# A change to a kernel

A Trainium2 kernel in Tile for eight cores. Each change is traced through the code before it is run; then its result is given, and at the end why.

## The inputs

From the reference program:

~~~python
D_MODEL = 1024
BATCH = 1
SEQ = 2048
DEPTH = 1
HEAD_DIM = 64
FOX_HEADS = 8
DIFF_HEADS = 4
FOX_WIDTH = FOX_HEADS * HEAD_DIM
DIFF_WIDTH = DIFF_HEADS * 2 * HEAD_DIM
MIX_WIDTH = FOX_WIDTH + DIFF_WIDTH
IN_WIDTH = 3 * FOX_WIDTH + FOX_HEADS + 3 * DIFF_WIDTH
D_FF = ((8 * D_MODEL // 3 + 255) // 256) * 256
BLOCK_Q = 128
EPS = 1e-6
kernel_name = "fox_diffattn_hybrid_adaln"
_drawn_inputs = setup_float32
def setup_float32(seed: int = 0) -> dict:
    key = jax.random.key(0)
    ks = jax.random.split(key, 20)
    f32 = jnp.float32
    nrm = lambda k, shape, s: jax.random.normal(k, shape, f32) * s
    d = D_MODEL
    return {
        "x": nrm(ks[0], (BATCH, SEQ, d), 1.0),
        "c": nrm(ks[1], (BATCH, d), 1.0),
        "ln1_g": 1.0 + nrm(ks[2], (DEPTH, d), 0.02),
        "ln2_g": 1.0 + nrm(ks[3], (DEPTH, d), 0.02),
        "w_ada": nrm(ks[4], (DEPTH, d, 6 * d), 0.5 * d ** -0.5),
        "b_ada": nrm(ks[5], (DEPTH, 6 * d), 0.02),
        "w_in": nrm(ks[6], (DEPTH, d, IN_WIDTH), d ** -0.5),
        "b_f": 1.5 + nrm(ks[7], (DEPTH, FOX_HEADS), 0.1),
        "fox_qk_g": 1.0 + nrm(ks[8], (DEPTH, 2, HEAD_DIM), 0.02),
        "diff_qk_g": 1.0 + nrm(ks[9], (DEPTH, 2, HEAD_DIM), 0.02),
        "diff_lam": nrm(ks[10], (DEPTH, 4, HEAD_DIM), 0.1),
        "diff_norm_g": 1.0 + nrm(ks[11], (DEPTH, 2 * HEAD_DIM), 0.02),
        "w_out": nrm(ks[12], (DEPTH, MIX_WIDTH, d), MIX_WIDTH ** -0.5),
        "w_gate": nrm(ks[13], (DEPTH, d, D_FF), d ** -0.5),
        "w_up": nrm(ks[14], (DEPTH, d, D_FF), d ** -0.5),
        "w_down": nrm(ks[15], (DEPTH, D_FF, d), D_FF ** -0.5),
    }
def setup_float32(seed=0):
    import zlib
    import numpy as np
    out = dict(_drawn_inputs(seed))
    spreads = {}
    factors = {'ln1_g': 8.0,
     'ln2_g': 8.0,
     'b_f': 8.0,
     'fox_qk_g': 8.0,
     'diff_qk_g': 8.0,
     'diff_lam': 3.723,
     'diff_norm_g': 26.131}
    for name, (base, spread) in spreads.items():
        noise = np.random.default_rng([zlib.crc32(name.encode()), seed]).standard_normal(out[name].shape)
        drawn = base * np.exp(spread * noise) if base else spread * noise
        out[name] = __import__('jax').numpy.asarray(drawn.astype(out[name].dtype))
    for name, factor in factors.items():
        out[name] = (out[name] * factor).astype(out[name].dtype)
    return out
def setup_inputs():
    return {k: jnp.asarray(v).astype(jnp.bfloat16) for k, v in setup_float32(0).items()}
~~~

## The kernel

This version passes the check below.

~~~python
import contextlib
import numpy as np
import concourse.bass as bass
import concourse.tile as tile
from concourse import mybir
from concourse.libnrt import (
    ArmIdentity,
    crosses_d2d,
    dma_engine_bitmask_d2d,
    dma_engine_full_bitmask,
)
AF = mybir.ActivationFunctionType
ALU = mybir.AluOpType
AX = mybir.AxisListType
BF = mybir.dt.bfloat16
FH = mybir.dt.float16
F32 = mybir.dt.float32
PSUM = bass.MemoryType.PSUM
ALL = [list(range(8))]
D = 1024
S = 2048
NF = 22
EPS = 1e-6
SC = 64.0
NEG = -1.0e30
NARM = 512
ROOT = {}
for _k in range(NARM):
    _a = ArmIdentity(_k, n=NARM)
    if _a.logical % 8 == 0:
        ROOT[(_k // 128, _a.logical)] = _a.pa
def link(src, dst):
    return dma_engine_bitmask_d2d() if crosses_d2d(src.pnc, dst.pnc) else dma_engine_full_bitmask()
def input_shard_spec():
    return {}
def kernel(tc, ins, outs):
    nc = tc.nc
    out = outs[0]
    pid = nc.sync.partition_id()
    slopes = np.array([2.0 ** (-2.0 * (r // 2 + 1)) for r in range(8)])
    pidx = np.arange(128)
    tab = np.zeros((8, 128, 18), np.float32)
    for r in range(8):
        for t in range(16):
            tab[r, :, t] = slopes[r] / SC * (128 * t + pidx)
        tab[r, :, 16] = 1.0 if r % 2 == 0 else 0.0
        tab[r, :, 17] = 0.0 if r % 2 == 0 else 1.0
    tabd = nc.inline_tensor(tab, name="percore")
    cst = np.zeros((128, 4, 128), np.float32)
    cst[:, 0] = np.eye(128)
    cst[:, 1] = pidx[:, None] <= pidx[None, :]
    cst[:, 2] = np.where(pidx[:, None] <= pidx[None, :], 0.0, NEG)
    cst[:, 3] = np.where(pidx[None, :] <= pidx[:, None], 0.0, NEG)
    cstd = nc.inline_tensor(cst, name="consts")
    with (
        tc.tile_pool(name="perm", bufs=1) as perm,
        tc.tile_pool(name="psum", bufs=1, space=PSUM) as pp,
        tc.tile_pool(name="dram", bufs=1, space=bass.MemoryType.DRAM) as dram,
    ):
        csf = perm.tile([128, 2, 128], F32, name="csf")
        idf = csf[:, 0, :]
        trif = csf[:, 1, :]
        idb = perm.tile([128, 128], BF, name="idb")
        idh = perm.tile([128, 128], FH, name="idh")
        onesf = perm.tile([128, 128], F32, name="onesf")
        onesb = perm.tile([128, 128], BF, name="onesb")
        pc = perm.tile([128, 18], F32, name="pc")
        nc.vector.memset(onesf[:], 1.0)
        nc.vector.memset(onesb[:], 1.0)
        gate = [perm.tile([128, 6, 2816], BF, name="gateA"), None]
        wout = perm.tile([128, 8, D], BF, name="wout", tag="wo")
        recv = [perm.tile([128, 8, 192], BF, name=f"recv{g}") for g in range(2)]
        xown = [perm.tile([128, D], BF, name="xo0"), None]
        acc = perm.tile([128, 4, 512], BF, name="acc", tag="x21")
        x23 = perm.tile([128, 2, D], BF, name="x23", tag="x20")
        x2 = [None, None]
        sb = perm.tile([128, 2, 512], BF, name="sb", tag="xo1")
        nsb = [0]
        g1b = perm.tile([128, D], BF, name="g1b")
        g2b = perm.tile([128, D], BF, name="g2b")
        mod48 = perm.tile([128, 48], F32, name="mod48")
        r16 = perm.tile([128, 16], F32, name="r16")
        a1 = perm.tile([128, 8], F32, name="a1")
        a2 = perm.tile([128, 8], F32, name="a2")
        vecT = perm.tile([128, 65], F32, name="vecT")
        small = perm.tile([128, 64], F32, name="small")
        modrow = perm.tile([4, 128], F32, name="modrow")
        modrow2 = perm.tile([4, 128], F32, name="modrow2")
        gdn = perm.tile([128, 1], F32, name="gdn")
        mhalf = perm.tile([128, 1], F32, name="mhalf")
        nc.vector.memset(mhalf[:], -0.5)
        epsc = perm.tile([128, 1], F32, name="epsc")
        nc.vector.memset(epsc[:], EPS)
        def rstd_ln(dst, ssq, n):
            nc.scalar.activation(dst, ssq, AF.Ln, bias=epsc[:], scale=1.0 / n)
            nc.scalar.activation(dst, dst, AF.Exp, scale=-0.5)
        def rstd_of(dst, ssq, n):
            nc.gpsimd.tensor_scalar(dst, ssq, 1.0 / n, EPS, ALU.mult, ALU.add)
            nc.gpsimd.tensor_tensor(dst, dst, mhalf[:, 0:1].to_broadcast(list(dst.shape)) if len(dst.shape) == 2 else mhalf[:, 0:1].unsqueeze(2).to_broadcast(list(dst.shape)), ALU.pow)
        nc.scalar.preload_act_table_set("natural_log_exp_and_others")
        attp = tc.tile_pool(name="attp", bufs=1)
        att = attp.__enter__()
        earlyp = tc.tile_pool(name="early", bufs=1, side="right")
        early = earlyp.__enter__()
        x0 = ins["x"][0]
        vecc = early.tile([8, 128], BF, name="vecc")
        vec = early.tile([128, 128], BF, name="vec")
        modrecv = early.tile([4, 8, 128], F32, name="modrecv", tag="u", bufs=2)
        modrecv2 = att.tile([4, 8, 128], F32, name="modrecv2")
        cmask = att.tile([128, 512], BF, name="cmask")
        maskT = att.tile([128, 128], BF, name="maskT")
        nc.scalar.dma_start(csf[:], cstd[:, 0:2, :])
        nc.scalar.dma_start(vecc[:], ins["c"][0].rearrange("(a b) -> a b", b=128))
        wada = early.tile([128, 8, 256], BF, name="wada", tag="u", bufs=2)
        wsrc = ins["w_ada"][0].rearrange("(k p) n -> p k n", p=128)
        nc.sync.dma_start(wada[:], wsrc[:, :, bass.ds(pid * 256, 256)])
        nc.scalar.dma_start(vec[0:8, :], ins["ln1_g"][0].rearrange("(a b) -> a b", b=128))
        nc.scalar.dma_start(vec[16:64, :], ins["b_ada"][0].rearrange("(a b) -> a b", b=128))
        nc.scalar.dma_start(vec[8:16, :], ins["ln2_g"][0].rearrange("(a b) -> a b", b=128))
        nc.scalar.dma_start(vec[64:65, :], ins["diff_norm_g"][0].unsqueeze(0))
        xn = []
        first = []
        def early_load(dst, src):
            d = nc.sync.dma_start(dst, src, allow_slow_non_contiguous=True)
            n = 3 if len(first) < 6 else 6
            if len(first) >= n:
                tc.add_manual_dep(d.ins, first[-n].ins.name,
                                  mybir.DependencyInfo(mybir.DependencyClass.Sync, mybir.DependencyReason.DATA),
                                  reason="few of the first loads in flight, so that the exchange does not queue behind them")
            first.append(d)
        def loadx(t):
            xt = early.tile([128, D], BF, name=f"xn{t}", tag="xn", bufs=2)
            early_load(xt[:], x0[128 * t:128 * t + 128, :])
            xn.append(xt)
        loadx(0)
        wraw = early.tile([128, 8, 449], BF, name="wraw")
        w0 = ins["w_in"][0].rearrange("(k p) n -> p k n", p=128)
        xst = early.tile([128, 2, D], BF, name="xst", tag="stg1")
        for i, (dst, n, off) in enumerate(((0, 64, pid * 64), (64, 64, pid * 64 + 512), (128, 64, pid * 64 + 1544),
                                           (192, 64, pid * 64 + 2056), (256, 1, pid + 1536), (257, 64, pid * 64 + 1024),
                                           (321, 128, (pid // 2) * 128 + 2568))):
            early_load(wraw[:, :, dst:dst + n], w0[:, :, bass.ds(off, n)])
            if i == 0:
                early_load(xst[:], x0[bass.ds(pid * 256, 256), :].rearrange("(q p) d -> p q d", p=128))
            if i == 2:
                loadx(1)
        for t in (2, 3):
            early_load(x23[:, t - 2, :], x0[128 * t:128 * t + 128, :])
            xn.append(x23[:, t - 2, :])
        bfb = early.tile([128, 1], BF, name="bfb")
        nc.sync.dma_start(bfb[:], ins["b_f"][:, bass.ds(pid, 1)].to_broadcast([128, 1]), allow_slow_non_contiguous=True)
        nc.sync.dma_start(pc[:], tabd[bass.ds(pid, 1), :, :].rearrange("a p c -> (a p) c"))
        gqt = early.tile([4, 64], BF, name="gqt")
        nc.sync.dma_start(gqt[0:2, :], ins["fox_qk_g"][0])
        nc.sync.dma_start(gqt[2:4, :], ins["diff_qk_g"][0])
        lamb = early.tile([128, 4, 64], BF, name="lamb")
        nc.sync.dma_start(lamb[:], ins["diff_lam"][:].to_broadcast([128, 4, 64]))
        csl = early.tile([128, 2, 128], F32, name="csl", tag="sq", bufs=2)
        nc.sync.dma_start(csl[:], cstd[:, 2:4, :])
        nc.vector.tensor_copy(idb[:], idf)
        sel = att.tile([4, 4, 128], BF, name="sel")
        nc.vector.tensor_copy(sel[:], csf[0:4, 0, 0:4].unsqueeze(2).to_broadcast([4, 4, 128]))
        bada4 = att.tile([4, 4, 128], BF, name="bada4")
        for i, off in ((0, 2048), (2, 5120)):
            nc.sync.dma_start(bada4[:, i:i + 2, :], ins["b_ada"][0][off:off + 1024].rearrange("(r j f) -> j r f", r=2, j=4))
        nc.vector.tensor_copy(idh[:], idf)
        xT0 = perm.tile([128, 8, 512], BF, name="xT0", tag="gB")
        xTa = [early.tile([128, 8, D], FH, name=f"xTa{j}") for j in range(2)]
        xTl = early.tile([128, 2, D], FH, name="xTl")
        def xtrans(t):
            ps = pp.tile([128, 8, 128], BF, name="psx", tag="s2", bufs=2)
            for k in range(8):
                nc.tensor.transpose(ps[:, k, :], xn[t][:, 128 * k:128 * k + 128], idb[:])
            if t % 2 == 1:
                nc.scalar.copy(xT0[:, :, 128 * t:128 * t + 128], ps[:])
            else:
                nc.vector.tensor_copy(xT0[:, :, 128 * t:128 * t + 128], ps[:])
        def share(j):
            ps = pp.tile([128, D], FH, name="psxl", tag="s2", bufs=2)
            for k in range(8):
                nc.tensor.transpose(ps[:, 128 * k:128 * k + 128], xsn[:, j, 128 * k:128 * k + 128], idh[:])
            if j == 0:
                nc.scalar.copy(xTl[:, j, :], ps[:])
            else:
                nc.vector.tensor_copy(xTl[:, j, :], ps[:])
        def share_send():
            with tc.collective(replica_groups=ALL, shared_outs=[xTa[0][:], xTa[1][:]], sems=2) as cc:
                incs = [cc.remote_dma_broadcast_einops(xTa[j][:], xTl[:, j, :], remote_sem=cc.sems[j], repeat="R p f -> S p R f") for j in range(2)]
                for j in range(2):
                    cc.wait_inc(cc.sems[j], incs[j], acquire=[xTa[j][:]])
        psc = pp.tile([128, 8], BF, name="psc", tag="tp")
        nc.tensor.transpose(psc[:], vecc[:], idb[0:8, 0:8])
        cT = small[:, 24:32]
        nc.vector.tensor_copy(cT, psc[:])
        nc.vector.tensor_scalar(small[:, 0:8], cT, -1.0, 80.0, ALU.mult, ALU.min)
        nc.scalar.activation(small[:, 0:8], small[:, 0:8], AF.Exp)
        nc.vector.tensor_scalar(small[:, 0:8], small[:, 0:8], 1.0, None, ALU.add)
        nc.vector.reciprocal(small[:, 8:16], small[:, 0:8])
        condh = perm.tile([128, 8], FH, name="condh")
        nc.vector.tensor_tensor(condh[:], cT, small[:, 8:16], ALU.mult)
        psm = pp.tile([128, 8], F32, name="psm", tag="u")
        for j in range(2):
            for k in range(8):
                nc.tensor.matmul(psm[:, j:j + 1], wada[:, k, 128 * j:128 * j + 128], condh[:, k:k + 1],
                                 start=(k == 0), stop=(k == 7))
        pay = perm.tile([128, 4], F32, name="pay")
        nc.vector.tensor_copy(pay[:, 0:2], psm[:, 0:2])
        psr = pp.tile([2, 128], F32, name="psr", tag="tp")
        nc.tensor.transpose(psr[:], pay[:, 0:2], idf)
        nc.vector.tensor_copy(modrow[0:2, :], psr[:])
        with tc.collective(replica_groups=ALL, shared_outs=[modrecv[0:2, :, :]], sems=1) as cc:
            inc = cc.remote_dma_broadcast_einops(modrecv[0:2, :, :], modrow[0:2, :], remote_sem=cc.sems[0], repeat="R p f -> S p R f")
            cc.wait_inc(cc.sems[0], inc, acquire=[modrecv[0:2, :, :]])
        ss = small[:, 16:20]
        so = small[:, 20:22]
        def stat(x, dst, on_act):
            if on_act:
                nc.scalar.activation(acc[:, 2:4, :].rearrange("p a b -> p (a b)"), x, AF.Square, accum_out=dst)
            else:
                nc.vector.tensor_tensor_reduce(acc[:, 0:2, :].rearrange("p a b -> p (a b)"), x, x, 1.0, 0.0, ALU.mult, ALU.add, dst)
        xsn = early.tile([128, 2, D], FH, name="xsn", tag="stg0")
        xtrans(0)
        for j in range(2):
            stat(xst[:, j, :], so[:, j:j + 1], j == 0)
        rstd_ln(pay[:, 2:4], so, D)
        for j in range(2):
            nc.vector.tensor_scalar(xsn[:, j, :], xst[:, j, :], pay[:, 2 + j:3 + j], None, ALU.mult)
        psv = pp.tile([128, 80], BF, name="psv", tag="tp")
        nc.tensor.transpose(psv[:, 0:65], vec[0:65, :], idb[0:65, 0:65])
        nc.vector.tensor_copy(vecT[:], psv[:, 0:65])
        psb = pp.tile([128, 8, 2], F32, name="psb", tag="tp")
        for r in range(8):
            nc.tensor.transpose(psb[:, r, :], modrecv[0:2, r, :], csf[0:2, 0, 0:2])
        nc.vector.tensor_tensor(mod48[:, 0:16].rearrange("p (r j) -> p r j", j=2), psb[:],
                                vecT[:, 16:32].rearrange("p (r j) -> p r j", j=2), ALU.add)
        nc.vector.scalar_tensor_tensor(a1[:], mod48[:, 8:16], 1.0, vecT[:, 0:8], ALU.add, ALU.mult)
        shb = early.tile([128, 8, 128], FH, name="shb")
        nc.vector.tensor_copy(shb[:], mod48[:, 0:8].unsqueeze(2).to_broadcast([128, 8, 128]))
        for j in range(2):
            share(j)
        share_send()
        wp = early.tile([128, 8, 449], FH, name="wp", tag="wp")
        for k in range(8):
            nc.vector.tensor_scalar(wp[:, k, :], wraw[:, k, :], a1[:, k:k + 1], None, ALU.mult)
        xtrans(1)
        for t in range(2):
            stat(xn[t][:], ss[:, t:t + 1], t == 0)
        rstd_ln(r16[:, 0:2], ss[:, 0:2], D)
        flow = []
        def load(dst, src):
            d = nc.sync.dma_start(dst, src)
            if len(flow) >= 2:
                tc.add_manual_dep(d.ins, flow[-2].ins.name,
                                  mybir.DependencyInfo(mybir.DependencyClass.Sync, mybir.DependencyReason.DATA),
                                  reason="at most two weight loads in flight, so that exchanges do not queue behind them")
            flow.append(d)
        xv = x0.rearrange("(g p s) d -> g s p d", g=2, s=8)
        for g in range(1):
            load(xown[g][:], xv[g][bass.ds(pid, 1), :, :].rearrange("s p d -> (s p) d"))
        wosrc = ins["w_out"][0].rearrange("(k p) n -> p k n", p=128)
        for k in range(0, 8, 2):
            load(wout[:, k:k + 2, :], wosrc[:, k:k + 2, :])
        gsrc = ins["w_gate"][0].rearrange("(k p) n -> p k n", p=128)
        for k in range(6):
            load(gate[0][:, k, :], gsrc[:, k, :])
        def wadb_load():
            wadb.append(perm.tile([128, 8, 512], BF, name="wadb", tag="gB"))
            nc.sync.dma_start(wadb[0][:], wsrc[:, :, bass.ds(pid * 512 + 2048, 512)])
            yield 1
        def gate_rest():
            gate[1] = perm.tile([128, 2, 2816], BF, name="gateB", tag="gB")
            for k in range(6, 8):
                load(gate[1][:, k - 6, :], gsrc[:, k, :])
            yield 1
        wadb = []
        bbc = early.tile([128, 449], F32, name="bbc")
        def bias():
            psbias = pp.tile([128, 449], F32, name="psbias", tag="tp")
            for k in range(8):
                nc.tensor.matmul(psbias[:], shb[:, k, :], wraw[:, k, :], start=(k == 0), stop=(k == 7))
            nc.vector.tensor_copy(bbc[:], psbias[:])
            nc.vector.tensor_tensor(bbc[:, 256:257], bbc[:, 256:257], bfb[:], ALU.add)
        gk = perm.tile([128, 2], F32, name="gk")
        gt4 = perm.tile([64, 4], F32, name="gt4")
        def gains():
            psg = pp.tile([64, 4], BF, name="psg", tag="tp")
            nc.tensor.transpose(psg[:], gqt[:], idb[0:4, 0:4])
            nc.vector.tensor_copy(gt4[:], psg[:])
            nc.vector.memset(gk[:], 1.0)
            for i in range(2):
                nc.vector.scalar_tensor_tensor(gk[0:64, i:i + 1], gt4[:, 2 * i:2 * i + 1], 0.125,
                                               gt4[:, 2 * i + 1:2 * i + 2], ALU.mult, ALU.mult)
        lprod = early.tile([128, 2, 64], F32, name="lprod", tag="sq", bufs=2)
        lsum = early.tile([128, 2], F32, name="lsum")
        sj = perm.tile([128, 1], F32, name="sj")
        lv = lamb[:].rearrange("p (a b) f -> p a b f", b=2)
        nc.vector.tensor_tensor(lprod[:], lv[:, :, 0, :], lv[:, :, 1, :], ALU.mult)
        nc.vector.tensor_reduce(lsum[:], lprod[:], axis=AX.X, op=ALU.add)
        nc.scalar.activation(lsum[:], lsum[:], AF.Exp)
        nc.vector.tensor_tensor(sj[:], lsum[:, 1:2], lsum[:, 0:1], ALU.subtract)
        nc.vector.tensor_scalar(sj[:], sj[:], -0.2, None, ALU.add)
        nc.vector.scalar_tensor_tensor(sj[:], sj[:], pc[:, 17:18], pc[:, 16:17], ALU.mult, ALU.add)
        nc.vector.memset(cmask[:, 0:384], 0.0)
        nc.vector.tensor_copy(cmask[:, 384:512], csl[:, 1, :])
        nc.vector.tensor_copy(maskT[:], csl[:, 0, :])
        V = att.tile([128, 16, 194], BF, name="V")
        nc.gpsimd.memset(V[:, :, 0:1], 1.0)
        nc.gpsimd.memset(V[:, :, 193:194], 1.0)
        stg = [early.tile([128, 4, 4, 128], FH, name=f"stg{i}", tag=f"stg{i}") for i in range(2)]
        mst = [att.tile([128, 4, 128], FH, name=f"mst{i}") for i in range(2)]
        for i in range(2):
            nc.gpsimd.memset(stg[i][:, :, :, 64:128], 0.0)
            nc.gpsimd.memset(stg[i][:, :, 0, 64:66], SC)
            nc.gpsimd.memset(stg[i][:, :, 2, 64:65], SC)
            nc.gpsimd.memset(stg[i][:, :, 1, 96:97], SC)
            nc.gpsimd.memset(stg[i][:, :, 3, 96:97], SC)
            nc.gpsimd.memset(mst[i][:], 0.0)
        Q, K = [], []
        for c in range(4):
            Q.append(att.tile([128, 2, 512], FH, name=f"Q{c}"))
            K.append(att.tile([128, 2, 512], FH, name=f"K{c}"))
        carry = att.tile([128, 5], F32, name="carry")
        nc.vector.memset(carry[:, 0:1], 0.0)
        npu = [0]
        lastmm = {}
        def inproj(c):
            u = early.tile([128, 4, 257], F32, name="u", tag="u", bufs=2)
            ssq = early.tile([128, 4, 4], F32, name="ssq", tag="ssq", bufs=2)
            for q in ((0, 2, 1, 3) if c == 1 else range(4)):
                t = 4 * c + q
                tg = ("u", "po0", "po1")[npu[0] % 3] if c < 2 else ("u", "s2")[t % 2]
                npu[0] += 1
                ps = pp.tile([128, 449], F32, name="psu", tag=tg, bufs=(2 if tg in ("s1", "s2") else 1))
                for k in range(8):
                    lastmm[t] = nc.tensor.matmul(ps[:], (xT0[:, k, 128 * q:128 * q + 128] if c == 0 else xTa[t % 2][:, t // 2, 128 * k:128 * k + 128]), wp[:, k, :], start=(k == 0), stop=(k == 7))
                    if k % 2 == 1 and k < 7:
                        yield 2 * 449
                if c == 0 and q == 0:
                    bias()
                vt = early.tile([128, 449], F32, name="vt", tag="vt", bufs=2)
                nc.scalar.activation(vt[:], ps[:], AF.Copy, scale=(r16[:, t:t + 1] if c == 0 else 1.0))
                nc.gpsimd.tensor_tensor(u[:, q, :], vt[:, 0:257], bbc[:, 0:257], ALU.add)
                nc.gpsimd.tensor_tensor(V[:, t, 1:193], vt[:, 257:449], bbc[:, 257:449], ALU.add)
                sq = early.tile([128, 4, 64], F32, name="sq", tag="sq", bufs=2)
                nc.scalar.activation(sq[:], u[:, q, 0:256].rearrange("p (a b) -> p a b", b=64), AF.Square)
                nc.vector.tensor_reduce(ssq[:, q, :], sq[:], axis=AX.X, op=ALU.add)
                yield 2 * 449
            rs = early.tile([128, 4, 4], F32, name="rs", tag="rs", bufs=2)
            rstd_ln(rs[:], ssq[:], 64)
            az = early.tile([128, 4], F32, name="az", tag="az", bufs=2)
            lf = early.tile([128, 4], F32, name="lf", tag="lf", bufs=2)
            zf = u[:, :, 256]
            nc.vector.scalar_tensor_tensor(az[:], zf, -1.0, zf, ALU.mult, ALU.min)
            nc.scalar.activation(az[:], az[:], AF.Exp)
            nc.scalar.activation(az[:], az[:], AF.Ln, bias=1.0)
            nc.vector.scalar_tensor_tensor(lf[:], zf, 0.0, az[:], ALU.min, ALU.subtract)
            lfs[c] = lf
            nc.gpsimd.tensor_copy(lfp[c][:, 0:1], carry[:, c:c + 1])
            for q in range(4):
                dst = lfp[c][:, q + 1:q + 2] if q < 3 else carry[:, c + 1:c + 2]
                nc.gpsimd.tensor_tensor(dst, lfp[c][:, q:q + 1], lf[:, q:q + 1], ALU.add)
            st = stg[c % 2]
            nc.gpsimd.tensor_copy(st[:, :, 3, 64], pc[:, 4 * c:4 * c + 4])
            for q in range(4):
                eng = nc.gpsimd if q == 0 else nc.vector
                eng.tensor_tensor(st[:, q, :, 0:64], u[:, q, 0:256].rearrange("p (a b) -> p a b", b=64),
                                  rs[:, q, :].unsqueeze(2).to_broadcast([128, 4, 64]), ALU.mult)
        lfs = {}
        lfp = [early.tile([128, 4], F32, name=f"lfp{c}") for c in range(4)]
        def qkt(c):
            st, lf = stg[c % 2], lfs[c]
            pscum = pp.tile([128, 4], F32, name="pscum", tag="tp")
            cum = nc.tensor.matmul(pscum[:], trif, lf[:], start=True, stop=False)
            if c == 0:
                tc.add_manual_dep(cum.ins, lastmm[6].ins.name,
                                  mybir.DependencyInfo(mybir.DependencyClass.NoSync, mybir.DependencyReason.SCHED_ONLY),
                                  reason="the next tiles' projection fills the time until the first chunk's statistics are there")
            nc.tensor.matmul(pscum[:], onesf[:], lfp[c][:], start=False, stop=True)
            nc.vector.tensor_scalar(st[:, :, 1, 64], pscum[:], -1.0 / SC, None, ALU.mult)
            nc.vector.scalar_tensor_tensor(st[:, :, 1, 65], pscum[:], -1.0 / SC, st[:, :, 1, 64], ALU.mult, ALU.subtract)
            yield 1024
            for base, dst, tg in ((0, Q, "tp"), (1, K, "s2")):
                ps = pp.tile([128, 2, 512], FH, name="psq", tag=tg, bufs=(1 if tg == "tp" else 2))
                for m in range(2):
                    for q in range(4):
                        nc.tensor.transpose(ps[:, m, 128 * q:128 * q + 128], st[:, q, base + 2 * m, :], idh[:])
                    if dst is K:
                        nc.scalar.activation(K[c][:, m, :], ps[:, m, :], AF.Copy, scale=gk[:, m:m + 1])
                    yield 512
                if dst is Q:
                    nc.vector.tensor_copy(Q[c][:], ps[:])
        def pass1(c):
            pm = att.tile([128, 2, 4, 4], F32, name="pm", tag="pm", bufs=2)
            ncol = c + 1 if c < 3 else 3
            nu = 0
            def bank(dt, w):
                nonlocal nu
                tg = ("s1", "s1", "u")[nu % 3] if c == 2 else "s1"
                nu += 1
                return pp.tile([128, w], dt, name="ps1", tag=tg, bufs=(2 if tg == "s1" else 1))
            def score(dst, m, q, kc, n):
                nc.tensor.matmul(dst, Q[c][:, m, 128 * q:128 * q + 128], K[kc][:, m, 0:n], start=True, stop=True)
            for m in range(2):
                for q in range(4):
                    n = 128 * (q + 1)
                    if c == 1 or (c == 2 and m == 1):
                        for kc in range(c):
                            ps = bank(F32, 512)
                            score(ps[:], m, q, kc, 512)
                            nc.vector.tensor_reduce(pm[:, m, q, kc:kc + 1], ps[:], axis=AX.X, op=ALU.max)
                            yield 512
                    elif c >= 2:
                        for kc in range(c):
                            ps = bank(F32, 512)
                            score(ps[:], m, q, kc, 512)
                            if kc == 2:
                                nc.vector.tensor_reduce(pm[:, m, q, 1:2], ps[:], axis=AX.X, op=ALU.max)
                            elif kc == 0:
                                nc.scalar.copy(acc[:, q, :], ps[:])
                            else:
                                b = nsb[0] % 2
                                nsb[0] += 1
                                nc.scalar.copy(sb[:, b, :], ps[:])
                                nc.vector.tensor_tensor(acc[:, q, :], acc[:, q, :], sb[:, b, :], ALU.max)
                            yield 512
                    ps = bank(F32, 512)
                    score(ps[:, 0:n], m, q, c, n)
                    jk = att.tile([128, 512], BF, name="jk", tag="jk", bufs=1)
                    nc.vector.tensor_tensor_reduce(jk[:, 0:n], ps[:, 0:n], cmask[:, 512 - n:512], 1.0, NEG, ALU.add, ALU.max, pm[:, m, q, ncol - 1:ncol])
                    yield n
                if c == 3 or (c == 2 and m == 0):
                    for w in (256, 128, 64):
                        nc.vector.tensor_tensor(acc[:, :, 0:w], acc[:, :, 0:w], acc[:, :, w:2 * w], ALU.max)
                    if c == 2:
                        nc.vector.memset(pm[:, m, :, 1:2], NEG)
                    nc.vector.tensor_reduce(pm[:, m, :, 0:1], acc[:, :, 0:64], axis=AX.X, op=ALU.max)
            yield 1024
            mx = att.tile([128, 2, 4], F32, name="mx", tag="mx", bufs=2)
            nc.vector.tensor_reduce(mx[:], pm[:, :, :, 0:ncol], axis=AX.X, op=ALU.max)
            ms = mst[c % 2]
            for m, col in ((0, 96), (1, 32)):
                nc.vector.tensor_scalar(ms[:, :, col], mx[:, m, :], -1.0 / SC, None, ALU.mult)
            yield 1024
            ps = pp.tile([128, 512], FH, name="psmx", tag="tp")
            for q in range(4):
                nc.tensor.transpose(ps[:, 128 * q:128 * q + 128], ms[:, q, :], idh[:])
            nc.vector.tensor_copy(Q[c][96:97, 0, :], ps[96:97, :])
            nc.scalar.copy(Q[c][96:97, 1, :], ps[32:33, :])
            yield 512
        def pass2(c):
            po = [pp.tile([128, 512], F32, name=f"po{i}", tag=f"po{i}") for i in range(2)]
            fox = [po[1][:, 129 + 65 * q:129 + 65 * q + 65] for q in range(4)]
            dif = [po[0][:, 129 * q:129 * q + 129] for q in range(3)] + [po[1][:, 0:129]]
            started = [False, False]
            nk = 4 * c + 4
            def pv(m, kt, q0, pt):
                for q in range(q0, 4):
                    if m == 0:
                        o, b, rhs = fox[q], 1, V[:, kt, 0:65]
                    else:
                        o, b, rhs = dif[q], (0 if q < 3 else 1), V[:, kt, 65:194]
                    nc.tensor.matmul(o, pt[:, 128 * (q - q0):128 * (q - q0) + 128], rhs, start=not started[b],
                                     stop=(kt == 4 * c + q), skip_group_check=True)
                    started[b] = True
                return (4 - q0) * (65 if m == 0 else 129)
            pend = []
            for m in (0, 1):
                for kt in range(nk):
                    q0 = max(0, kt - 4 * c)
                    n = 512 - 128 * q0
                    tg = ("s2", "s2", "tp")[kt % 3] if c >= 1 else "s2"
                    ps = pp.tile([128, 512], F32, name="ps2", tag=tg, bufs=(2 if tg == "s2" else 1))
                    kc, ki = divmod(kt, 4)
                    nc.tensor.matmul(ps[:, 0:n], K[kc][:, m, 128 * ki:128 * ki + 128], Q[c][:, m, 128 * q0:512], start=True, stop=(kt < 4 * c))
                    if kt >= 4 * c:
                        nc.tensor.matmul(ps[:, 0:128], idb[:], maskT[:], start=False, stop=True)
                    pt = att.tile([128, 512], BF, name="pt", tag="pt", bufs=4)
                    nc.scalar.activation(pt[:, 0:n], ps[:, 0:n], AF.Exp)
                    pend.append((m, kt, q0, pt))
                    yield n
                    if len(pend) > 2:
                        yield pv(*pend.pop(0))
            while pend:
                yield pv(*pend.pop(0))
            at = att.tile([128, 4, 192], BF, name="at", tag="at", bufs=2)
            ri = att.tile([128, 8], F32, name="ri", tag="ri", bufs=2)
            fx = po[1][:, 129:389].rearrange("p (q e) -> p q e", e=65)
            d3 = po[0][:, 0:387].rearrange("p (q e) -> p q e", e=129)
            nc.vector.reciprocal(ri[:, 0:4], fx[:, :, 0])
            nc.vector.reciprocal(ri[:, 4:7], d3[:, :, 128])
            nc.vector.reciprocal(ri[:, 7:8], po[1][:, 128:129])
            nc.vector.tensor_scalar(ri[:, 4:8], ri[:, 4:8], sj[:], None, ALU.mult)
            nc.vector.tensor_tensor(at[:, :, 0:64], fx[:, :, 1:65], ri[:, 0:4].unsqueeze(2).to_broadcast([128, 4, 64]), ALU.mult)
            nc.vector.tensor_tensor(at[:, 0:3, 64:192], d3[:, :, 0:128], ri[:, 4:7].unsqueeze(2).to_broadcast([128, 3, 128]), ALU.mult)
            nc.vector.tensor_scalar(at[:, 3, 64:192], po[1][:, 0:128], ri[:, 7:8], None, ALU.mult)
            rv = recv[c // 2][64 * (c % 2):64 * (c % 2) + 64, :, :]
            with tc.collective(replica_groups=ALL, shared_outs=[rv], sems=1) as cc:
                inc = cc.remote_dma_broadcast_einops(rv, at[:], remote_sem=cc.sems[0], rearrange="R (pl S) q c -> S (q pl) R c")
                cc.wait_inc(cc.sems[0], inc, acquire=[rv])
            yield 0
        def xtr():
            for t in (2, 3):
                xtrans(t)
                stat(xn[t][:], ss[:, t:t + 1], t == 2)
                yield 1024
            rstd_ln(r16[:, 2:4], ss[:, 2:4], D)
            gains()
        def mods2a():
            psm2 = pp.tile([128, 8], F32, name="psm2", tag="tp")
            for j in range(4):
                for k in range(8):
                    nc.tensor.matmul(psm2[:, j:j + 1], wadb[0][:, k, 128 * j:128 * j + 128], condh[:, k:k + 1],
                                     start=(k == 0), stop=(k == 7))
            pay2 = perm.tile([128, 4], F32, name="pay2")
            nc.vector.tensor_copy(pay2[:], psm2[:, 0:4])
            yield 512
            psr2 = pp.tile([4, 128], F32, name="psr2", tag="tp")
            nc.tensor.transpose(psr2[:], pay2[:], idf)
            nc.vector.tensor_copy(modrow2[:], psr2[:])
            yield 512
        def mods2():
            psb = pp.tile([128, 8, 4], F32, name="psb2", tag="tp")
            for r in range(8):
                nc.tensor.transpose(psb[:, r, :], modrecv2[:, r, :], csf[0:4, 0, 0:4])
            nc.vector.tensor_tensor(mod48[:, 16:48].rearrange("p (r j) -> p r j", j=4), psb[:],
                                    vecT[:, 32:64].rearrange("p (r j) -> p r j", j=4), ALU.add)
            nc.vector.scalar_tensor_tensor(a2[:], mod48[:, 32:40], 1.0, vecT[:, 8:16], ALU.add, ALU.mult)
            nc.vector.tensor_scalar(gdn[:], vecT[:, 64:65], 0.8, None, ALU.mult)
            yield 512
            modb = att.tile([4, 4, 128], BF, name="modb", tag="pt", bufs=4)
            nc.gpsimd.tensor_tensor(modb[:, 0:2, :], modrecv2[:, 0:2, :], bada4[:, 0:2, :], ALU.add)
            nc.gpsimd.tensor_tensor(modb[:, 2:4, :], modrecv2[:, 6:8, :], bada4[:, 2:4, :], ALU.add)
            for dst, base, f in ((g1b, 0, 1.0), (g2b, 2, 0.5)):
                for h in range(2):
                    psd = pp.tile([128, 512], F32, name="psd", tag="u")
                    for j in range(4):
                        nc.tensor.matmul(psd[:, 128 * j:128 * j + 128], sel[:, j, :], modb[:, base + h, :], start=True, stop=True)
                    nc.scalar.activation(dst[:, 512 * h:512 * h + 512], psd[:], AF.Copy, scale=f)
                    yield 512
        def chain(*gs):
            for g in gs:
                yield from g
        T_IN = 4 * 8 * 449
        T_QK = 1024 + 2048
        T_X = 4096
        def tot1(c):
            return 8 * 512 * c + 2 * 1280 + 512 + 2048
        def tot2(c):
            return (8 * c) * 512 + 2 * 1280 + (16 * c + 10) * 194
        def merge(*streams):
            live = [[0, tot, g, a, b] for g, tot, a, b in streams]
            while live:
                s = min(live, key=lambda e: e[3] + (e[4] - e[3]) * e[0] / e[1])
                try:
                    s[0] += next(s[2])
                except StopIteration:
                    live.remove(s)
        late = late2 = latep = late2p = up = down = downA = None
        def exch2():
            with tc.collective(replica_groups=ALL, shared_outs=[modrecv2[:]], sems=1) as cc:
                inc = cc.remote_dma_broadcast_einops(modrecv2[:], modrow2[:], remote_sem=cc.sems[0], repeat="R p f -> S p R f")
                cc.wait_inc(cc.sems[0], inc, acquire=[modrecv2[:]])
            yield 1
        ND = 6
        dsrc = ins["w_down"][0].rearrange("(f p) n -> p f n", p=128)
        def open_late():
            nonlocal late, latep, up, downA
            earlyp.__exit__(None, None, None)
            latep = tc.tile_pool(name="late", bufs=1, side="right", reuse_waits="tile")
            late = latep.__enter__()
            up = late.tile([128, 8, 2816], BF, name="up")
            usrc = ins["w_up"][0].rearrange("(k p) n -> p k n", p=128)
            for n0 in (0, 1408):
                for k in range(0, 8, 2):
                    load(up[:, k:k + 2, n0:n0 + 1408], usrc[:, k:k + 2, n0:n0 + 1408])
            downA = late.tile([128, ND, D], BF, name="downA")
            for f in range(0, ND, 2):
                load(downA[:, f:f + 2, :], dsrc[:, f:f + 2, :])
            yield 1
        def open_down():
            nonlocal late2, late2p, down
            attp.__exit__(None, None, None)
            late2p = tc.tile_pool(name="late2", bufs=1, reuse_waits="tile")
            late2 = late2p.__enter__()
            down = late2.tile([128, NF - ND, D], BF, name="down")
            xown[1] = perm.tile([128, D], BF, name="xo1", tag="xo1")
            load(xown[1][:], xv[1][bass.ds(pid, 1), :, :].rearrange("s p d -> (s p) d"))
            for f in range(ND, NF, 2):
                load(down[:, f - ND:f - ND + 2, :], dsrc[:, f:f + 2, :])
            acts[1] = late2.tile([128, NF, 128], BF, name="actT1")
            yield 1
        h2T = [None, None]
        def outproj(g):
            rv = recv[g][:].rearrange("p (h j) c -> p h j c", j=2)
            dsum = late.tile([128, 4, 128], F32, name="dsum", tag="dsum", bufs=1)
            nc.vector.tensor_tensor(dsum[:], rv[:, :, 0, 64:192], rv[:, :, 1, 64:192], ALU.add)
            fo = late.tile([128, 4, 128], BF, name="fo", tag="fo", bufs=1)
            nc.gpsimd.tensor_copy(fo[:].rearrange("p a (j c) -> p a j c", j=2), rv[:, :, :, 0:64])
            dsq = late.tile([128, 4, 128], F32, name="dsq", tag="yt", bufs=2)
            nc.scalar.activation(dsq[:], dsum[:], AF.Square)
            s4 = late.tile([128, 4], F32, name="s4", tag="s4", bufs=2)
            nc.vector.tensor_reduce(s4[:], dsq[:], axis=AX.X, op=ALU.add)
            (rstd_ln if g == 0 else rstd_of)(s4[:], s4[:], 128)
            dn = late.tile([128, 4, 128], BF, name="dn", tag="dn", bufs=1)
            nc.vector.tensor_tensor(dn[:], dsum[:], s4[:].unsqueeze(2).to_broadcast([128, 4, 128]), ALU.mult)
            yield 4096
            ps = pp.tile([128, 8, 128], BF, name="psmt", tag="u" if g == 0 else "tp")
            for k in range(4):
                nc.tensor.transpose(ps[:, k, :], fo[:, k, :], idb[:])
            for k in range(4):
                nc.tensor.transpose(ps[:, 4 + k, :], dn[:, k, :], idb[:])
            yield 1024
            x2[g] = perm.tile([128, D], F32, name=f"x2{g}", tag=f"x2{g}")
            mixT = late.tile([128, 8, 128], BF, name="mixT", tag="mh", bufs=1)
            nc.vector.tensor_copy(mixT[:, 0:4, :], ps[:, 0:4, :])
            nc.vector.tensor_scalar(mixT[:, 4:8, :], ps[:, 4:8, :], gdn[:], None, ALU.mult)
            s1 = late.tile([128, 4], F32, name="s1", tag="s1t", bufs=2)
            hn = late.tile([128, D], BF, name="hn", tag="mh2", bufs=1)
            for h in range(2):
                po = pp.tile([128, 512], F32, name="pso", tag="u" if g == 0 else ("u", "tp")[h])
                for k in range(8):
                    nc.tensor.matmul(po[:], mixT[:, k, :], wout[:, k, 512 * h:512 * h + 512], start=(k == 0), stop=(k == 7))
                    yield 512
                hs = slice(512 * h, 512 * h + 512)
                nc.vector.tensor_tensor(x2[g][:, hs], po[:], g1b[:, hs], ALU.mult)
                nc.vector.tensor_tensor(x2[g][:, hs], x2[g][:, hs], xown[g][:, hs], ALU.add)
                nc.scalar.activation(hn[:, hs], x2[g][:, hs], AF.Square, accum_out=s1[:, h:h + 1])
            nc.vector.tensor_tensor(s1[:, 2:3], s1[:, 0:1], s1[:, 1:2], ALU.add)
            (rstd_ln if g == 0 else rstd_of)(s1[:, 3:4], s1[:, 2:3], D)
            nc.scalar.activation(hn[:, 0:512], x2[g][:, 0:512], AF.Copy, scale=s1[:, 3:4])
            nc.vector.tensor_scalar(hn[:, 512:1024], x2[g][:, 512:1024], s1[:, 3:4], None, ALU.mult)
            yield 4096
            ps = pp.tile([128, 8, 128], BF, name="psht", tag="u" if g == 0 else "tp")
            for k in range(8):
                nc.tensor.transpose(ps[:, k, :], hn[:, 128 * k:128 * k + 128], idb[:])
            ht = late.tile([128, 8, 128], BF, name=f"h2T{g}")
            for k in range(8):
                if k % 3 == 2:
                    nc.scalar.activation(ht[:, k, :], ps[:, k, :], AF.Identity, scale=a2[:, k:k + 1], bias=mod48[:, 24 + k:25 + k])
                else:
                    nc.vector.tensor_scalar(ht[:, k, :], ps[:, k, :], a2[:, k:k + 1], mod48[:, 24 + k:25 + k], ALU.mult, ALU.add)
            h2T[g] = ht
            yield 1024
        T_O = 4096 + 1024 + 8192 + 4096 + 1024
        acts = [None, None]
        ntile = [0]
        def gateup(g, lone):
            acts[g] = acts[g] or late.tile([128, NF, 128], BF, name=f"actT{g}")
            actT = acts[g]
            for f0 in range(0, NF, 2):
                tags = ("u",) if f0 < 2 * lone else ("u", "s1", "s1") if g == 0 else ("u", "s1", "s1", "s2", "s2")
                tg = tags[ntile[0] % len(tags)]
                ntile[0] += 1
                ps = pp.tile([128, 4, 128], F32, name="pgu", tag=tg, bufs=(2 if tg in ("s1", "s2") else 1))
                for w, b in (((gate[0], gate[1]), 0), ((up,), 2)):
                    for i in range(2):
                        f = f0 + i
                        for k in range(8):
                            nc.tensor.matmul(ps[:, b + i, :], w[-1 if len(w) == 1 else k // 6][:, k if len(w) == 1 else k % 6, 128 * f:128 * f + 128], h2T[g][:, k, :], start=(k == 0), stop=(k == 7))
                        yield 1024
                sl = late.tile([128, 2, 128], F32, name="sl", tag="sl", bufs=2)
                nc.scalar.activation(sl[:], ps[:, 0:2, :], AF.Tanh, scale=0.5)
                nc.vector.scalar_tensor_tensor(sl[:], sl[:], 1.0, ps[:, 0:2, :], ALU.add, ALU.mult)
                nc.vector.tensor_tensor(actT[:, f0:f0 + 2, :], sl[:], ps[:, 2:4, :], ALU.mult)
        GU = 4096 // 2
        def downp(g):
            actT = acts[g]
            if g == 0:
                acts.append(perm.tile([128, 8, D], BF, name="og8", tag="wo"))
            og8g = acts[2]
            hold = contextlib.ExitStack()
            if g == 1:
                to_root = hold.enter_context(tc.collective(replica_groups=ALL, shared_outs=[og8g[:]], sems=4))
            ov = out[0].rearrange("(g p s) d -> g p s d", g=2, s=8)
            for i, (n0, n) in enumerate(((0, 512), (512, 512)) if g == 0 else ((0, 256), (256, 256), (512, 256), (768, 256))):
                py = pp.tile([128, 512], F32, name="py", tag=f"po{i % 2}")
                for f in range(NF):
                    nc.tensor.matmul(py[:, 0:n], actT[:, f, :], (downA[:, f, n0:n0 + n] if f < ND else down[:, f - ND, n0:n0 + n]), start=(f == 0), stop=(f == NF - 1))
                    yield n
                hs = slice(n0, n0 + n)
                og = late.tile([128, 512], BF, name="og", tag="og", bufs=2)
                yt = late.tile([128, 512], F32, name="yt", tag="yt", bufs=2)
                nc.vector.tensor_tensor(yt[:, 0:n], py[:, 0:n], g2b[:, hs], ALU.mult)
                nc.vector.tensor_tensor(og[:, 0:n], yt[:, 0:n], x2[g][:, hs], ALU.add)
                og8 = og8g[:, :, hs]
                if g == 0:
                    with tc.collective(replica_groups=ALL, shared_outs=[og8], sems=1) as cc:
                        inc = cc.remote_dma_broadcast_einops(og8, og[:, 0:n], remote_sem=cc.sems[0], repeat="R p f -> S p R f")
                        cc.wait_inc(cc.sems[0], inc, acquire=[og8])
                else:
                    for arm in tc.SwitchCoreId([mybir.EngineType.Pool], n=NARM):
                        me, rank = arm.pa, arm.logical % 8
                        root = ROOT[(arm.node_id_4, arm.logical - rank)]
                        to_root.remote_dma(og8[:, rank, :], og[:, 0:n], remote_sem=to_root.sems[i], pid=root.pnc,
                                           routing_id=root.rid, dma_engine_mask=link(me, root))
                        if rank == 0:
                            peers = [ArmIdentity(int(arm) - int(arm) % 8 + p, n=NARM).pa for p in range(8)]
                            to_root.wait_inc(to_root.sems[i], sum(link(p, me).bit_count() for p in peers), acquire=[og8])
                nc.sync.dma_start(ov[g][:, :, hs], og8)
            hold.close()
        merge(
            (inproj(0), T_IN, 0, 1), (inproj(1), T_IN, 1, 2), (inproj(2), T_IN, 2, 3), (inproj(3), T_IN, 3.01, 3.8),
            (xtr(), 2048, 0.1, 0.4), (wadb_load(), 1, 1.01, 1.02), (gate_rest(), 1, 3.01, 3.02), (mods2a(), 1024, 2.1, 2.3), (exch2(), 1, 3, 3),
            (qkt(0), T_QK, 1.6, 1.95), (qkt(1), T_QK, 2.45, 3), (qkt(2), T_QK, 3.3, 3.7), (qkt(3), T_QK, 4.25, 4.6), (open_late(), 1, 5.01, 5.02),
            (pass1(0), tot1(0), 2, 2.6), (pass1(1), tot1(1), 3, 4), (pass1(2), tot1(2), 4, 4.9), (pass1(3), tot1(3), 5.05, 5.9),
            (pass2(0), tot2(0), 4, 4.3), (pass2(1), tot2(1), 4.3, 5), (pass2(2), tot2(2), 5.05, 6), (pass2(3), tot2(3), 6, 7),
            (open_down(), 1, 7.01, 7.02), (mods2(), 512 * 5, 4.6, 4.9),
            (outproj(0), T_O, 5.22, 5.85), (gateup(0, 4), NF * GU, 5.95, 8),
            (outproj(1), T_O, 7.5, 8.3), (downp(0), 22528, 7.95, 9),
            (gateup(1, 0), NF * GU, 9, 10), (downp(1), 22528, 10, 11),
        )
        late2p.__exit__(None, None, None)
        latep.__exit__(None, None, None)
~~~

## The check

Each version is built for the chip and then run in the instruction-level simulator with its race detector on. The run must end, and the outputs must be finite and agree with the reference within bounds. A version can fail by a data race, a semaphore race, a deadlock, NaN or inf, wrong values, a read of memory that it has not written, or a refusal by the build. The simulator fills memory that was never written with NaN and refuses most reads of bytes that still belong to an earlier tile. Tile gives a tile its slot at its first write; tiles of one tag take their slots in the order in which the code first writes them, while other ready work may be reordered; a deadlock over slots is found when the kernel is built.

## Change 1, to the kernel above

~~~diff
--- before.py
+++ after.py
@@ -703,7 +703,7 @@
             (xtr(), 2048, 0.1, 0.4), (wadb_load(), 1, 1.01, 1.02), (gate_rest(), 1, 3.01, 3.02), (mods2a(), 1024, 2.1, 2.3), (exch2(), 1, 3, 3),
             (qkt(0), T_QK, 1.6, 1.95), (qkt(1), T_QK, 2.45, 3), (qkt(2), T_QK, 3.3, 3.7), (qkt(3), T_QK, 4.25, 4.6), (open_late(), 1, 5.01, 5.02),
             (pass1(0), tot1(0), 2, 2.6), (pass1(1), tot1(1), 3, 4), (pass1(2), tot1(2), 4, 4.9), (pass1(3), tot1(3), 5.05, 5.9),
-            (pass2(0), tot2(0), 4, 4.3), (pass2(1), tot2(1), 4.3, 5), (pass2(2), tot2(2), 5.05, 6), (pass2(3), tot2(3), 6, 7),
+            (pass2(0), tot2(0), 4, 4.3), (pass2(1), tot2(1), 4.3, 5), (pass2(2), tot2(2), 5.05, 6.2), (pass2(3), tot2(3), 6.21, 7),
             (open_down(), 1, 7.01, 7.02), (mods2(), 512 * 5, 4.6, 4.9),
             (outproj(0), T_O, 5.22, 5.85), (gateup(0, 4), NF * GU, 5.95, 8),
             (outproj(1), T_O, 7.5, 8.3), (downp(0), 22528, 7.95, 9),
~~~

### Trace

1. The diff has one hunk, one line of the `merge(...)` call. `pass2(2)` goes from interval (5.05, 6) to (5.05, 6.2), and `pass2(3)` from (6, 7) to (6.21, 7). No tile, shape, index or semaphore is edited. What can move is the order of emitted code touching tags `po0`, `po1`, `s2`, `tp`, `pt`, `at`, `ri`, and the two collectives into `recv[1]`.

2. The merge rule: `s = min(live, key=lambda e: e[3] + (e[4] - e[3]) * e[0] / e[1])`. The totals decide where each stream ends. In `pass2(2)`, the scores give per m 8·512 + 1280 = 5376, so 10752 for both. The pv steps have 4·8 + 10 = 42 units at 65 and 42 at 129, 42·194 = 8148. `tot2(2)` is 16·512 + 2560 + 42·194 = 18900, equal to the yields. For c = 3: 24·512 + 2560 + 58·194 = 26100, again equal. Each stream's last pv yield therefore sets the key at its end, 6.2 or 7; the epilogue runs on the following `next`, then `yield 0` leaves the key there.

3. Can `pass2(3)` be entered before the epilogue of `pass2(2)`, so that new `po` tiles precede the old readers? The epilogue is chosen at 6.2 and the first step of `pass2(3)` at 6.21. Rounding is far below 0.01. The order is epilogue, collective, then new `po0`/`po1` tiles. The first `pv` of c = 3 waits on the Vector reads of the old slot through Tile's release; those reads depend only on work emitted earlier. No cycle arises.

4. Does `pass2(3)` still follow its inputs? `Q[3]` rows 0 to 127 and `K[3]` come from `qkt(3)`, ending at 4.6. Row 96 is written by `nc.vector.tensor_copy(Q[c][96:97, 0, :], ...)` and its Scalar neighbour in `pass1(3)`, ending at 5.9. V tiles 12 to 15 come from `inproj(3)`, at 3.8. All precede 6.21. `pass2(2)` still starts at 5.05, after `pass1(2)` at 4.9.

5. The slower `pass2(2)` now interleaves differently with `pass1(3)`, `outproj(0)` and `gateup(0)`. Could single-slot `tp` be held across another stream's turn? In `pass2`, `ps2` is allocated, written by the score matmul (plus the mask matmul where `kt >= 4 * c`), and read by `AF.Exp` before `yield n`. In `pass1(3)`, `psmx` is allocated, filled by four transposes and copied twice before its yield. Neither stays open over a yield, so no other stream's `tp` tile is emitted in between. First trip kt = 0 uses `s2`, kt = 2 uses `tp`, kt = 11 uses `tp`; each is closed within its step.

6. Do `gateup(0)` tiles collide, now that they overlap `pass2(2)` from 5.95 to 6.2 as well? `pgu` uses `"u"` while `f0 < 8`, reaching f0 = 8 at 5.95 + 2.05·8/22 = 6.70, and then `u`/`s1`. `pass2` uses `s2`, `tp`, `po0`, `po1`: disjoint. A `pgu` tile spans yields, but its other claimants, `outproj(0)` on `u` and `pass1(3)` on `s1`, end at 5.85 and 5.9.

7. `pt` has four slots and `pend` holds at most three before popping; no second user remains after `mods2` at 4.9. `at` and `ri` have two slots, c = 2 and c = 3 taking one each, each reused only after the earlier chunk's readers.

8. Does the pool closure still come after the last `att` use? `open_down` starts at 7.01 and calls `attp.__exit__`; the epilogue of `pass2(3)` and its collective run at key 7. 6.21 + 0.79 rounds to about 7, under 7.01. The new tiles of `late2` then wait by `reuse_waits="tile"`. `xo1` and `x21` reuse also follows `pass1(3)`, whose interval is unchanged.

9. Collective order: chunk 2 into partitions 0 to 63 of `recv[1]`, then chunk 3 into 64 to 127, the same on every core. `outproj(1)`, their reader, starts at 7.5, after both `cc.wait_inc(..., acquire=[rv])`. The flow loads are issued at 5.01 and from 7.01, so their order against these collectives stays.

10. Numerics are unaffected: `started` and every start flag belong to one `pass2` instance, whose internal order is unchanged. The riskiest altered access is the first `pv` of chunk 3 into `po0`/`po1`, closed by the 6.2 end and 6.21 start together with Tile's slot release. No fault was found; a pass is the forecast.

Verdict before the run: it passes the check (chance of passing: 96 in 100).

### Result

The version passed the check.

## Why change 1 passed

A near version deadlocked:

~~~text
concourse.bass_interp.DeadlockException: Deadlock detected!
Tile po1_1767 (needed by I-1797, InstMatmult from kernel.py::462) is waiting for a slot of tag 'po1' (without tag= or offset=, a tile's tag is its name) of pool 'psum' (bufs=1); all of that tag's slots are held by po1_1390.
Tile ps2_1855 (needed by I-1856, InstMatmult from kernel.py::474) is waiting for a slot of tag 'tp' of pool 'psum' (bufs=1); all of that tag's slots are held by ps2_1838.
[cut]
~~~

From that version to this one:

~~~diff
--- before.py
+++ after.py
@@ -704,5 +704,5 @@
             (qkt(0), T_QK, 1.6, 1.95), (qkt(1), T_QK, 2.45, 3), (qkt(2), T_QK, 3.3, 3.7), (qkt(3), T_QK, 4.25, 4.6), (open_late(), 1, 5.01, 5.02),
             (pass1(0), tot1(0), 2, 2.6), (pass1(1), tot1(1), 3, 4), (pass1(2), tot1(2), 4, 4.9), (pass1(3), tot1(3), 5.05, 5.9),
-            (pass2(0), tot2(0), 4, 4.3), (pass2(1), tot2(1), 4.3, 5), (pass2(2), tot2(2), 5.05, 6.2), (pass2(3), tot2(3), 6, 7),
+            (pass2(0), tot2(0), 4, 4.3), (pass2(1), tot2(1), 4.3, 5), (pass2(2), tot2(2), 5.05, 6.2), (pass2(3), tot2(3), 6.21, 7),
             (open_down(), 1, 7.01, 7.02), (mods2(), 512 * 5, 4.6, 4.9),
             (outproj(0), T_O, 5.22, 5.85), (gateup(0, 4), NF * GU, 5.95, 8),
~~~

In this version `pass2(2)` is fully emitted, epilogue included, before `pass2(3)` begins. The easiest thing to break is the single slots of `po0` and `po1` together with the four slots of `pt`. The line that protects them is `(pass2(2), tot2(2), 5.05, 6.2), (pass2(3), tot2(3), 6.21, 7)`. The yields sum to `tot2(2)` = 18900, so the epilogue, which reads `po` last, is picked at key 6.2, below 6.21.

The near version differs only in starting `pass2(3)` at 6. `pass2(2)` then stands at 0.95/1.15 of its total, about 15600 of 18900, with several m = 1 score tiles still to come. The first `pv` of chunk 3 (m = 0, bank `po[1]`) needs a new `po1`. That matches the message: `po1_1767` waits on `po1_1390`, likely chunk 2's tile.

Chunk 2 frees `po1` only in its epilogue, after its remaining `pt` tiles. The two `pend` lists can ask for up to 3 + 3 `pt` tiles of four, and chunk 3's are freed only by the blocked `pv`. A score tile whose `AF.Exp` lacks a `pt` keeps `tp`, which likely explains `ps2_1855` behind `ps2_1838`. The `pt` link is inferred, since the message is cut.

The deciding rule is Tile's slot rule stated in the check. In the earlier passing kernel both keys meet at 6, and `min` takes the earlier-listed `pass2(2)`.

On a chip. No chip run of this version is shown, and a pass in the simulator leaves that open.

The trace in hindsight. Step 3 decided it, with step 2's totals: the epilogue at 6.2 precedes the new `po` tiles at 6.21. The recount agrees: 10752 + 8148 = 18900, and 26100 for c = 3.

Step 7 is loose in "no second user remains after `mods2` at 4.9". `pass2(2)` and `pass2(3)` both take `pt`, and only the 6.2/6.21 split keeps them apart.

Step 6 is incomplete in "its other claimants, `outproj(0)` on `u` and `pass1(3)` on `s1`". `outproj(1)` also takes `u`, from 7.5, while `gateup(0)` runs to 8; the change leaves that pair alone, and the pass settles it for the checker.

Step 9 is incomplete in "The flow loads are issued at 5.01 and from 7.01". Others are issued before the merge and, by `gate_rest`, at 3.01; they too come before both collectives, so its conclusion stands.

The pass also settles the rounding doubts of steps 3 and 8. No step rested on left-out lines.

To carry over. When the intervals of merged generator streams move, check that each stream's end key stays below the next one's start, or equals it with the earlier stream listed first, wherever both hold the same single-slot accumulator tag over their yields and also draw on a smaller ring (`pt` here), and count that ring, which both would fill if they overlapped.
